# A change to a kernel

A Trainium2 kernel in Tile. Each change is traced through the code before it is run; then its result is given, and at the end why.

## The reference

~~~python
import math
import jax, jax.numpy as jnp
from jax import lax
import numpy as np
D_MODEL = 2048
BATCH = 1
SEQ = 512
DEPTH = 1
DEC_BATCH = 1
DEC_SEQ = 1024
PAST_LEN = 128
HEAD_DIM = 64
N_HEADS_A = 16
N_KV_HEADS_A = 4
GROUP_A = N_HEADS_A // N_KV_HEADS_A
WINDOW = 128
BLOCK = 128
N_HEADS_B = 8
D_A = N_HEADS_A * HEAD_DIM
D_KV_A = N_KV_HEADS_A * HEAD_DIM
D_B = N_HEADS_B * 2 * HEAD_DIM
D_MIX = D_A + D_B
SPLIT_WIDTHS = [D_A, D_KV_A, D_KV_A, D_A, D_B, D_B, D_B, D_B]
D_IN_PROJ = sum(SPLIT_WIDTHS)
SPLIT_POINTS = [int(c) for c in np.cumsum(SPLIT_WIDTHS)[:-1]]
NUM_BUCKETS = 32
MAX_DISTANCE = 128
EPS = 1e-6
kernel_name = "hymba_swa_sink_diffattn_t5bias_encoder"
def rms_norm(x, g):
    xf = x.astype(jnp.float32)
    y = xf * lax.rsqrt(jnp.mean(xf * xf, axis=-1, keepdims=True) + EPS)
    return (y * g.astype(jnp.float32)).astype(x.dtype)
def t5_bucket(rel):
    half = NUM_BUCKETS // 2
    max_exact = half // 2
    bucket = jnp.where(rel > 0, half, 0)
    n = jnp.abs(rel)
    nf = jnp.maximum(n, 1).astype(jnp.float32)
    large = max_exact + (jnp.log(nf / max_exact) / math.log(MAX_DISTANCE / max_exact)
                         * (half - max_exact)).astype(jnp.int32)
    large = jnp.minimum(large, half - 1)
    return bucket + jnp.where(n < max_exact, n, large)
def window_gqa(q, k, v, sink, rel_bias_a):
    B, S = q.shape[0], q.shape[1]
    nb = S // BLOCK
    qb = q.reshape(B, nb, BLOCK, N_KV_HEADS_A, GROUP_A, HEAD_DIM)
    pad = ((0, 0), (BLOCK, BLOCK), (0, 0), (0, 0))
    kp = jnp.pad(k, pad).reshape(B, nb + 2, BLOCK, N_KV_HEADS_A, HEAD_DIM)
    vp = jnp.pad(v, pad).reshape(B, nb + 2, BLOCK, N_KV_HEADS_A, HEAD_DIM)
    kb = jnp.concatenate([kp[:, :-2], kp[:, 1:-1], kp[:, 2:]], axis=2)
    vb = jnp.concatenate([vp[:, :-2], vp[:, 1:-1], vp[:, 2:]], axis=2)
    s = jnp.einsum('bnqhgd,bnkhd->bnhgqk', qb, kb).astype(jnp.float32) * (HEAD_DIM ** -0.5)
    qi = jnp.arange(BLOCK)[:, None]
    kj = jnp.arange(3 * BLOCK)[None, :]
    rel = kj - BLOCK - qi
    bias = rel_bias_a[t5_bucket(rel)].astype(jnp.float32)
    bias = bias.transpose(2, 0, 1).reshape(N_KV_HEADS_A, GROUP_A, BLOCK, 3 * BLOCK)
    kpos = jnp.arange(nb)[:, None] * BLOCK - BLOCK + kj
    valid = ((jnp.abs(rel) <= WINDOW)[None]
             & ((kpos >= 0) & (kpos < S))[:, None, :])
    s = jnp.where(valid[None, :, None, None], s + bias, -jnp.inf)
    sink_l = jnp.broadcast_to(sink.astype(jnp.float32).reshape(1, 1, N_KV_HEADS_A, GROUP_A, 1, 1),
                              s.shape[:-1] + (1,))
    p = jax.nn.softmax(jnp.concatenate([s, sink_l], axis=-1), axis=-1)[..., :-1]
    o = jnp.einsum('bnhgqk,bnkhd->bnqhgd', p.astype(v.dtype), vb)
    return o.reshape(B, S, D_A)
def diff_attention(q, k, v, lam, lam_init, subln_g, rel_bias_b):
    B, S = q.shape[0], q.shape[1]
    nb = S // BLOCK
    qb = q.reshape(B, nb, BLOCK, N_HEADS_B, 2, HEAD_DIM).transpose(1, 0, 2, 3, 4, 5)
    kpos = jnp.arange(S)
    scale = HEAD_DIM ** -0.5
    def one_block(args):
        qblk, n = args
        s = jnp.einsum('bqhcd,bkhcd->bhcqk', qblk, k).astype(jnp.float32) * scale
        qpos = n * BLOCK + jnp.arange(BLOCK)
        rel = kpos[None, :] - qpos[:, None]
        bias = rel_bias_b[t5_bucket(rel)].astype(jnp.float32).transpose(2, 0, 1)
        p = jax.nn.softmax(s + bias[None, :, None], axis=-1)
        pd = p[:, :, 0] - lam * p[:, :, 1]
        return jnp.einsum('bhqk,bkhe->bqhe', pd.astype(v.dtype), v)
    o = lax.map(one_block, (qb, jnp.arange(nb)))
    o = o.transpose(1, 0, 2, 3, 4).reshape(B, S, N_HEADS_B, 2 * HEAD_DIM)
    o = rms_norm(o, subln_g) * (1.0 - lam_init)
    return o.reshape(B, S, D_B)
def mixer_layer(x, layer_idx, norm_g, w_in, w_out, sink, lq1, lk1, lq2, lk2, subln_g, rel_bias):
    B, S, _ = x.shape
    h = rms_norm(x, norm_g) @ w_in
    qa, ka, va, ga, qb, kb, vb, gb = jnp.split(h, SPLIT_POINTS, axis=-1)
    oa = window_gqa(qa.reshape(B, S, N_HEADS_A, HEAD_DIM),
                    ka.reshape(B, S, N_KV_HEADS_A, HEAD_DIM),
                    va.reshape(B, S, N_KV_HEADS_A, HEAD_DIM),
                    sink, rel_bias[:, :N_HEADS_A])
    lam_init = 0.8 - 0.6 * math.exp(-0.3 * layer_idx)
    lam = (jnp.exp(jnp.sum(lq1.astype(jnp.float32) * lk1.astype(jnp.float32)))
           - jnp.exp(jnp.sum(lq2.astype(jnp.float32) * lk2.astype(jnp.float32))) + lam_init)
    ob = diff_attention(qb.reshape(B, S, N_HEADS_B, 2, HEAD_DIM),
                        kb.reshape(B, S, N_HEADS_B, 2, HEAD_DIM),
                        vb.reshape(B, S, N_HEADS_B, 2 * HEAD_DIM),
                        lam, lam_init, subln_g, rel_bias[:, N_HEADS_A:])
    mixed = jnp.concatenate([jax.nn.silu(ga) * oa, jax.nn.silu(gb) * ob], axis=-1)
    return x + mixed @ w_out
def encode(x, norm_g, w_in, w_out, sink, lambda_q1, lambda_k1, lambda_q2, lambda_k2, subln_g,
           rel_bias, final_g):
    for l in range(DEPTH):
        x = mixer_layer(x, l, norm_g[l], w_in[l], w_out[l], sink[l], lambda_q1[l], lambda_k1[l],
                        lambda_q2[l], lambda_k2[l], subln_g[l], rel_bias)
    return rms_norm(x, final_g)
def setup_inputs(seed: int = 0) -> dict:
    key = jax.random.key(seed)
    ks = jax.random.split(key, 13)
    f32 = jnp.float32
    return {
        "x_prompt": jax.random.normal(ks[0], (BATCH, SEQ, D_MODEL), f32),
        "x_sample": jax.random.normal(ks[1], (DEC_BATCH, DEC_SEQ, D_MODEL), f32),
        "norm_g": 1.0 + 0.05 * jax.random.normal(ks[2], (DEPTH, D_MODEL), f32),
        "w_in": jax.random.normal(ks[3], (DEPTH, D_MODEL, D_IN_PROJ), f32) * D_MODEL ** -0.5,
        "w_out": jax.random.normal(ks[4], (DEPTH, D_MIX, D_MODEL), f32) * D_MIX ** -0.5,
        "sink": 0.5 * jax.random.normal(ks[5], (DEPTH, N_HEADS_A), f32),
        "lambda_q1": 0.1 * jax.random.normal(ks[6], (DEPTH, HEAD_DIM), f32),
        "lambda_k1": 0.1 * jax.random.normal(ks[7], (DEPTH, HEAD_DIM), f32),
        "lambda_q2": 0.1 * jax.random.normal(ks[8], (DEPTH, HEAD_DIM), f32),
        "lambda_k2": 0.1 * jax.random.normal(ks[9], (DEPTH, HEAD_DIM), f32),
        "subln_g": 1.0 + 0.05 * jax.random.normal(ks[10], (DEPTH, 2 * HEAD_DIM), f32),
        "rel_bias": 0.1 * jax.random.normal(ks[11], (NUM_BUCKETS, N_HEADS_A + N_HEADS_B), f32),
        "final_g": 1.0 + 0.05 * jax.random.normal(ks[12], (D_MODEL,), f32),
    }
def reference(x_prompt, x_sample, norm_g, w_in, w_out, sink, lambda_q1, lambda_k1, lambda_q2,
              lambda_k2, subln_g, rel_bias, final_g):
    y_prompt = encode(x_prompt, norm_g, w_in, w_out, sink, lambda_q1, lambda_k1, lambda_q2,
                      lambda_k2, subln_g, rel_bias, final_g)
    y_sample = encode(x_sample, norm_g, w_in, w_out, sink, lambda_q1, lambda_k1, lambda_q2,
                      lambda_k2, subln_g, rel_bias, final_g)
    return (y_prompt, y_sample)
_drawn_inputs = setup_inputs
def setup_inputs(seed=0):
    import zlib
    import numpy as np
    out = dict(_drawn_inputs(seed))
    spreads = {}
    factors = {'sink': 8.0, 'lambda_q1': 6.483, 'lambda_k2': 8.0, 'subln_g': 3.083}
    for name, (base, spread) in spreads.items():
        noise = np.random.default_rng([zlib.crc32(name.encode()), seed]).standard_normal(out[name].shape)
        drawn = base * np.exp(spread * noise) if base else spread * noise
        out[name] = __import__('jax').numpy.asarray(drawn.astype(out[name].dtype))
    for name, factor in factors.items():
        out[name] = (out[name] * factor).astype(out[name].dtype)
    return out
~~~

## The kernel

This version passes the check below. Parts that the changes do not touch are left out, as marked.

~~~python
import math
from contextlib import ExitStack
import concourse.bass as bass
import concourse.tile as tile
from concourse import mybir
from concourse.masks import make_identity
from concourse._compat import with_exitstack
F32 = mybir.dt.float32
F32R = mybir.dt.float32r
AF = mybir.ActivationFunctionType
ALU = mybir.AluOpType
PSUM = bass.MemoryType.PSUM
DRAM = bass.MemoryType.DRAM
P = 128
DM = 2048
KT = DM // P
TC = 512
HB = 8
NKV = 4
GRP = 4
DH = 64
EPS = 1e-6
LAM_INIT = 0.8 - 0.6 * math.exp(-0.3 * 0)
MASKED = -1.0e30
C_QB, C_KB, C_QA, C_KA, C_GA, C_GB = 0, 8, 16, 24, 26, 34
N_FM = 42
LB = 2048
LA = 512
GAP_AS = 2.0
GAP_BS = 1.1
GAP_AP = 1.3
GAP_BP = 1.3
def raw(ap):
    return ap.bitcast(F32)
@with_exitstack
def kernel_body(
    ctx: ExitStack,
    tc: tile.TileContext,
    xt_p: bass.AP,
# ... lines 40 to 56 left out
):
    nc = tc.nc
    V, S, T = nc.vector, nc.scalar, nc.tensor
    dma = nc.sync.dma_start
    const = ctx.enter_context(tc.tile_pool(name="const", bufs=1))
    dram = ctx.enter_context(tc.tile_pool(name="dram", bufs=1, space=DRAM))
    ident = const.tile([P, P], F32, name="ident")
    make_identity(nc, ident)
    ones = const.tile([P, P], F32, name="ones")
    nc.gpsimd.memset(ones, 1.0)
    ones_r = const.tile([P, P], F32R, name="ones_r")
    V.tensor_copy(ones_r, ones)
    eps = const.tile([P, 1], F32, name="eps")
    nc.gpsimd.memset(eps, EPS)
    ng = const.tile([P, KT], F32, name="ng")
    dma(out=ng, in_=norm_g)
    fg = const.tile([P, KT], F32, name="fg")
    sg = const.tile([P, 1], F32, name="sg")
    nsink = const.tile([P, 4 * NKV], F32, name="nsink")
    lamv = const.tile([P, 2], F32, name="lamv")
    lsum = const.tile([P, 2], F32, name="lsum")
    def constants():
        dma(out=fg, in_=final_g)
        dma(out=sg, in_=subln_g)
        V.tensor_scalar(out=sg, in0=sg, scalar1=0.5 * (1.0 - LAM_INIT), scalar2=None, op0=ALU.mult)
        dma(out=nsink, in_=sink.to_broadcast([P, 4 * NKV]))
        V.tensor_scalar(out=nsink, in0=nsink, scalar1=-1.0, scalar2=None, op0=ALU.mult)
        nc.gpsimd.memset(lamv, 1.0)
        with tc.tile_pool(name="lam", bufs=1) as lp:
            lin = lp.tile([P, 4, DH], F32, name="lin")
            for n, src in enumerate((lq1, lk1, lq2, lk2)):
                dma(out=lin[:, n, :], in_=src.to_broadcast([P, DH]))
            lprod = lp.tile([P, DH], F32, name="lprod")
# ... lines 90 to 94 left out
        S.activation(out=lsum, in_=lsum, func=AF.Exp)
        V.tensor_tensor(out=lamv[:, 1:2], in0=lsum[:, 0:1], in1=lsum[:, 1:2], op=ALU.subtract)
        V.tensor_scalar(out=lamv[:, 1:2], in0=lamv[:, 1:2], scalar1=LAM_INIT, scalar2=None, op0=ALU.add)
    rep_a = [dram.tile([P, LA], F32, name=f"rep_a{h}") for h in range(16)]
    rep_b = [dram.tile([P, LB], F32, name=f"rep_b{h}") for h in range(HB)]
    def bias_rows(psp, pool):
        constants()
        yield
        rb = const.tile([33, 24], F32, name="rb")
        nc.gpsimd.memset(rb[32:33], MASKED)
        dma(out=rb[0:32], in_=rel_bias)
        row_a = dram.tile([16, LA], F32, name="row_a")
        row_b = dram.tile([HB, LB], F32, name="row_b")
        for n in range(1 + LB // TC):
            oh = pool.tile([P, TC], F32, name="xr")
            dma(out=oh[0:33], in_=oh_a if n == 0 else oh_b[:, (n - 1) * TC:n * TC])
            m, heads = (16, rb[:, 0:16]) if n == 0 else (HB, rb[:, 16:24])
            ps = psp.tile([P, 512], F32, name="pp")
            T.matmul(ps[0:m, :], lhsT=heads, rhs=oh[0:33], start=True, stop=True)
            o = ev.tile([P, TC], F32, name="o", bufs=2)
            V.tensor_copy(o[0:m], ps[0:m, :])
            dma(out=row_a if n == 0 else row_b[:, (n - 1) * TC:n * TC], in_=o[0:m])
            yield
        for h in range(16):
            dma(out=rep_a[h], in_=row_a[h:h + 1, :].to_broadcast([P, LA]))
            yield
        for h in range(HB):
            dma(out=rep_b[h], in_=row_b[h:h + 1, :].to_broadcast([P, LB]))
            yield
    def toeplitz(rep, length, start, width):
        flat = rep.rearrange("a b -> (a b)")[P - 1:P - 1 + P * (length - 1)]
        return flat.rearrange("(p l) -> p l", l=length - 1)[:, start - P + 1:start - P + 1 + width]
# ... lines 127 to 129 left out
    def make_batch(nm, xt, yt, ntok, normed):
        b = Record()
        b.nm, b.xt, b.yt, b.n, b.normed = nm, xt, yt, ntok, normed
        b.nch = ntok // TC
        b.nb = ntok // P
        b.fm = [dram.tile([P, ntok], F32, name=f"fm_{nm}{c}") for c in range(N_FM)]
        b.v = [dram.tile([ntok, 256], F32, name=f"v_{nm}{g}") for g in range(5)]
        b.rstd = [dram.tile([1, ntok], F32, name=f"rstd_{nm}{h}") for h in range(HB)]
        b.mix = [[dram.tile([P, TC], F32, name=f"mix_{nm}{c}_{k}") for k in range(KT)] for c in range(b.nch)]
        return b
    bs = make_batch("s", xt_s, yt_s, 1024, False)
    bp_ = make_batch("p", xt_p, yt_p, 512, True)
    act = ctx.enter_context(tc.tile_pool(name="act", bufs=KT))
    ev = ctx.enter_context(tc.tile_pool(name="ev", bufs=2))
    nrm = ctx.enter_context(tc.tile_pool(name="nrm", bufs=1))
    def sum_squares(acc, t, first):
        sq = ev.tile([P, TC], F32, name="sq", bufs=2)
        S.activation(out=acc if first else sq, in_=t, func=AF.Square)
        if not first:
            V.tensor_tensor(out=acc, in0=acc, in1=sq, op=ALU.add)
    def rsqrt_mean(dst, src, n):
        S.activation(out=dst, in_=src, func=AF.Sqrt, scale=1.0 / n, bias=eps)
        V.reciprocal(out=dst, in_=dst)
    def rstd_of(acc, psp):
        ps = psp.tile([P, 512], F32, name="pp")
        for t in range(TC // P):
            T.matmul(ps[:, t:t + 1], lhsT=acc[:, t * P:(t + 1) * P], rhs=ones[:, 0:1], start=True, stop=True)
        rc = nrm.tile([P, TC // P], F32, name="rc", bufs=3)
        rsqrt_mean(rc, ps[:, 0:TC // P], DM)
        ps = psp.tile([P, 512], F32, name="pp")
        for t in range(TC // P):
            T.matmul(ps[:, t * P:(t + 1) * P], lhsT=rc[:, t:t + 1].to_broadcast([P, P]), rhs=ident, start=True, stop=True)
        return rc, ps
    def norm_of(b, acc, psp, pool):
        rc, ps = rstd_of(acc, psp)
        rb = pool.tile([P, TC], F32, name="rb_", bufs=2)
        V.tensor_copy(rb, ps)
        b.norms.append((rc, rb))
    def fetch(b, c, k, pool):
        xr = pool.tile([P, TC], F32, name="xr")
        dma(out=xr, in_=b.xt[k * P:(k + 1) * P, c * TC:(c + 1) * TC])
        return xr
    def new_chunk():
        ch = Record()
        ch.hi, ch.lo = [], []
        return ch
    def split_x(ch, xr, k, pool, scale=None):
        hi = pool.tile([P, TC], F32R, name="hi")
        lo = pool.tile([P, TC], F32R, name="lo")
        if scale is None:
            S.copy(out=hi, in_=xr)
            V.tensor_tensor(out=lo, in0=xr, in1=raw(hi), op=ALU.subtract)
        else:
            S.activation(out=hi, in_=xr, func=AF.Copy, scale=scale)
            V.scalar_tensor_tensor(out=lo, in0=xr, scalar=scale, in1=raw(hi), op0=ALU.mult, op1=ALU.subtract)
        ch.hi.append(hi)
        ch.lo.append(lo)
    def load_mix(b, c, pool):
        ch = new_chunk()
        for k in range(KT):
            hi = pool.tile([P, TC], F32R, name="hi")
            lo = pool.tile([P, TC], F32R, name="lo")
            dma(out=raw(lo), in_=b.mix[c][k])
            S.copy(out=hi, in_=raw(lo))
            V.tensor_tensor(out=lo, in0=raw(lo), in1=raw(hi), op=ALU.subtract)
            ch.hi.append(hi)
            ch.lo.append(lo)
        return ch
    def weights(src, wp, before=None):
        a, c = src.shape[1], src.shape[2]
        wr = wp.tile([P, a, c], F32, name="wr")
        dma(out=wr, in_=src)
        if before:
            before()
        wh = wp.tile([P, a, c], F32R, name="wh")
        S.copy(out=wh, in_=wr)
        wl = wp.tile([P, a, c], F32R, name="wl")
        V.tensor_tensor(out=wl, in0=wr, in1=raw(wh), op=ALU.subtract)
        return wh, wl
    def project(chs, w, psp, wp):
        ps = [psp.tile([P, 512], F32, name="pp") for _ in chs]
        for part in range(4):
            wh, wl = weights(w[:, 4 * part:4 * part + 4, :], wp)
            for j in range(4):
                k = 4 * part + j
                for n, ch in enumerate(chs):
                    T.matmul(ps[n], lhsT=wh[:, j, :], rhs=ch.hi[k], start=(k == 0), stop=False)
                    T.matmul(ps[n], lhsT=wh[:, j, :], rhs=ch.lo[k], start=False, stop=False)
                for n, ch in enumerate(chs):
                    T.matmul(ps[n], lhsT=wl[:, j, :], rhs=ch.hi[k], start=False, stop=(k == KT - 1))
                yield len(chs) * 3 * 0.216
        return ps
    def in_fm(b, chs, c, psp, wp):
        ps = yield from project(chs, w_fm[c], psp, wp)
        gate = c >= C_GA
        f = 0.125 if c < C_KB or C_QA <= c < C_KA else 1.0
        for n, ch in enumerate(chs):
            o = ev.tile([P, TC], F32, name="o", bufs=2)
            h = ps[n]
            if not b.normed:
                V.scalar_tensor_tensor(out=o, in0=h, scalar=f, in1=b.norms[n][1], op0=ALU.mult, op1=ALU.mult)
                h = o
            elif not gate:
                S.activation(out=o, in_=h, func=AF.Copy, scale=f)
            if gate:
                th = ev.tile([P, TC], F32, name="sq", bufs=2)
                S.activation(out=th, in_=h, func=AF.Tanh, scale=0.5)
                V.scalar_tensor_tensor(out=o, in0=th, scalar=1.0, in1=h, op0=ALU.add, op1=ALU.mult)
            dma(out=b.fm[c][:, n * TC:(n + 1) * TC], in_=o)
        done.add((b.nm, "fm", c))
    def in_v(b, chs, g, psp, wp, before=None):
        ps = [[psp.tile([P, 2, 256], F32, name="pp") for _ in range(2)] for _ in chs]
        for part in range(8):
            wh, wl = weights(w_v[g][:, 2 * part:2 * part + 2, :], wp, before and (lambda: before(g, part)))
            for j in range(2):
                k = 2 * part + j
                for n, ch in enumerate(chs):
                    for t in range(4):
# ... lines 248 to 253 left out
                        T.matmul(o, lhsT=ch.lo[k][:, tok], rhs=wh[:, j, :], start=False, stop=(k == KT - 1),
                                 skip_group_check=True)
                yield len(chs) * 12 * 0.109
        if before:
            before(g, 8)
        for n, ch in enumerate(chs):
            for t in range(4):
                o = ev.tile([P, 256], F32, name="ov", bufs=2)
                f = 1.0 if b.normed else b.norms[n][0][:, t:t + 1]
                S.activation(out=o, in_=ps[n][t // 2][:, t % 2, :], func=AF.Copy, scale=f)
                dma(out=b.v[g][n * TC + t * P:n * TC + (t + 1) * P, :], in_=o)
        done.add((b.nm, "v", g))
    def in_v_all(b, chs, psp, wp, before=None):
        for g in range(5):
            yield from in_v(b, chs, g, psp, wp, before)
    def in_fm_all(b, chs, psp, wp):
        order = []
        for pr in range(2):
            order += [C_KA + pr] + [C_QA + 4 * pr + j for j in range(4)] + [C_GA + 4 * pr + j for j in range(4)]
        for h in range(HB):
            order += [C_KB + h, C_QB + h, C_GB + h]
        for c in order:
            yield from in_fm(b, chs, c, psp, wp)
    def out_proj(b, c, ch, psp, wp, yp):
        y = yp.tile([P, KT, TC], F32, name="y")
        acc = yp.tile([P, TC], F32, name="acc")
        for d in range(KT):
            xr = yp.tile([P, TC], F32, name="xr", bufs=2)
            dma(out=xr, in_=b.xt[d * P:(d + 1) * P, c * TC:(c + 1) * TC])
            ps = yield from project([ch], w_o[d], psp, wp)
            V.tensor_tensor(out=y[:, d, :], in0=ps[0], in1=xr, op=ALU.add)
            sum_squares(acc, y[:, d, :], d == 0)
        _, r = rstd_of(acc, psp)
        for d in range(KT):
            V.scalar_tensor_tensor(out=y[:, d, :], in0=y[:, d, :], scalar=fg[:, d:d + 1], in1=r, op0=ALU.mult, op1=ALU.mult)
            if d % 2 == 1:
                rows = slice((d - 1) * P, (d + 1) * P)
                dma(out=b.yt[rows, c * TC:(c + 1) * TC].rearrange("(d p) t -> p d t", p=P), in_=y[:, d - 1:d + 1, :])
        yield 1.3
    def need(*keys):
        for k in keys:
            while k not in done:
                yield None
    def load_qk(at, tagname, src, n, bufs=2):
        lo = at.tile([P, n], F32R, name=f"{tagname}_lo", bufs=bufs)
        dma(out=raw(lo)[0:DH], in_=src)
        dma(out=raw(lo)[DH:P], in_=src)
        hi = at.tile([P, n], F32R, name=f"{tagname}_hi", bufs=bufs)
        S.copy(out=hi, in_=raw(lo))
        return hi, lo
    def attention_a(b, at, gap, pss, pst, pso, psp):
        n, nb = b.n, b.nb
        def load_head(kv):
            lo_rows = slice(DH, P) if kv % 2 == 0 else slice(0, DH)
            rows = slice(0, DH) if kv % 2 == 0 else slice(DH, P)
            k_hi, k_lo = load_qk(at, "k", b.fm[C_KA + kv // 2][(kv % 2) * DH:(kv % 2 + 1) * DH, :], n, 1)
            V.tensor_tensor(out=k_lo, in0=raw(k_lo), in1=raw(k_hi), op=ALU.subtract)
            vv = at.tile([P, nb, P], F32R, name="vv")
            dma(out=raw(vv)[:, :, lo_rows], in_=b.v[0][:, kv * DH:(kv + 1) * DH].rearrange("(j p) d -> p j d", p=P))
            S.copy(out=vv[:, :, rows], in_=raw(vv)[:, :, lo_rows])
            V.tensor_tensor(out=vv[:, :, lo_rows], in0=raw(vv)[:, :, lo_rows], in1=raw(vv)[:, :, rows], op=ALU.subtract)
            bias = at.tile([P, GRP, 384], F32, name="bias")
            for g in range(GRP):
                dma(out=bias[:, g, :], in_=toeplitz(rep_a[kv * GRP + g], LA, 127, 384))
            return k_hi, k_lo, vv, bias
        def load_q(kv, i):
            q_lo = at.tile([P, GRP, P], F32R, name="q_lo")
            q_hi = at.tile([P, GRP, P], F32R, name="q_hi", bufs=2)
# ... lines 322 to 328 left out
        def scores(u):
            kv, i, gp = u.at
            k_hi, k_lo, _, bias = u.head
            u.k0 = max(i - 1, 0)
            u.nk = (min(i + 1, nb - 1) - u.k0 + 1) * P
            nk, keys = u.nk, slice(u.k0 * P, u.k0 * P + u.nk)
            b0 = (u.k0 - i + 1) * P
            ns = nsink[:, kv * GRP + 2 * gp:kv * GRP + 2 * gp + 2]
            nm = at.tile([P, 2], F32, name="nm", bufs=3)
            z = at.tile([P, 2], F32, name="z", bufs=3)
            t = u.t = at.tile([P, 2, 384], F32, name="t", bufs=3)
            s = pss.tile([P, 2, 512], F32, name="s")
            for g in range(2):
                qt = u.q[:, 2 * gp + g, :]
                T.matmul(s[:, g, 0:nk], lhsT=qt, rhs=k_hi[:, keys], start=True, stop=False)
                T.matmul(s[:, g, 0:nk], lhsT=qt, rhs=k_lo[:, keys], start=False, stop=True)
            for g in range(2):
                V.tensor_tensor_reduce(
                    out=t[:, g, 0:nk], in0=s[:, g, 0:nk], in1=bias[:, 2 * gp + g, b0:b0 + nk], scale=-1.0,
                    scalar=ns[:, g:g + 1], op0=ALU.add, op1=ALU.min, accum_out=nm[:, g:g + 1],
                )
                S.activation(out=t[:, g, 0:nk], in_=t[:, g, 0:nk], func=AF.Exp, scale=-1.0,
                             bias=nm[:, g:g + 1], accum_out=z[:, g:g + 1])
            V.tensor_tensor(out=nm, in0=nm, in1=ns, op=ALU.subtract)
            S.activation(out=nm, in_=nm, func=AF.Exp)
            V.tensor_tensor(out=z, in0=z, in1=nm, op=ALU.add)
            V.reciprocal(out=z, in_=z)
            for g in range(2):
                V.tensor_scalar(out=t[:, g, 0:nk], in0=t[:, g, 0:nk], scalar1=z[:, g:g + 1], scalar2=None, op0=ALU.mult)
        def turn(u, j0, j1):
            if j0 == 0:
                u.ph = at.tile([P, 3, 2, P], F32R, name="ph", bufs=2)
                u.pl = at.tile([P, 3, 2, P], F32R, name="pl", bufs=2)
            tp = pst.tile([P, 2, 2, P], F32, name="tp")
            for j in range(j0, j1):
                for g in range(2):
                    T.transpose(out=tp[:, j - j0, g, :], in_=u.t[:, g, j * P:(j + 1) * P], identity=ident)
            tp = tp[:, 0:j1 - j0]
            S.copy(out=u.ph[:, j0:j1], in_=tp)
            V.tensor_tensor(out=u.pl[:, j0:j1], in0=tp, in1=raw(u.ph)[:, j0:j1], op=ALU.subtract)
        def values(u):
            kv, i, gp = u.at
            vv = u.head[2]
            lo_rows = slice(DH, P) if kv % 2 == 0 else slice(0, DH)
            rows = slice(0, DH) if kv % 2 == 0 else slice(DH, P)
            gr = (kv // 2) * GRP + 2 * gp
            o = pso.tile([P, 512], F32, name="o_ps")[:, 0:256]
            for j in range(u.nk // P):
                T.matmul(o, lhsT=vv[:, u.k0 + j, :], rhs=u.ph[:, j].rearrange("p g q -> p (g q)"), start=(j == 0), stop=False)
                T.matmul(o, lhsT=vv[:, u.k0 + j, :], rhs=u.pl[:, j].rearrange("p g q -> p (g q)"), start=False,
                         stop=(j == u.nk // P - 1))
            gt = at.tile([P, 256], F32, name="gt", bufs=2)
            for g in range(2):
                dma(out=gt[rows, g * P:(g + 1) * P], in_=b.fm[C_GA + gr + g][rows, i * P:(i + 1) * P])
            oa = at.tile([P, 256], F32, name="oa", bufs=2)
            S.copy(out=oa[rows], in_=o[lo_rows])
            V.tensor_tensor(out=oa[rows], in0=o[rows], in1=oa[rows], op=ALU.add)
            V.scalar_tensor_tensor(out=oa[rows], in0=oa[rows], scalar=0.5, in1=gt[rows], op0=ALU.mult, op1=ALU.mult)
            c, ii = i // (TC // P), i % (TC // P)
            for g in range(2):
                dma(out=b.mix[c][gr + g][rows, ii * P:(ii + 1) * P], in_=oa[rows, g * P:(g + 1) * P])
        def finish(u):
            turn(u, 0, 2)
            yield gap
            if u.nk > 2 * P:
                turn(u, 2, 3)
                yield gap
            values(u)
            yield gap
        yield from need((b.nm, "v", 0))
        prev = None
        for kv in range(NKV):
            gr = (kv // 2) * GRP
            yield from need((b.nm, "fm", C_KA + kv // 2), *((b.nm, "fm", C_QA + 2 * kv + j) for j in range(2)),
                            *((b.nm, "fm", C_GA + gr + g) for g in range(GRP)))
            loaded = load_head(kv)
            for i in range(nb):
                q = load_q(kv, i)
                for gp in range(2):
                    u = Record()
                    u.at, u.head, u.q = (kv, i, gp), loaded, q
                    scores(u)
                    yield gap
                    if prev:
                        yield from finish(prev)
                    prev = u
        yield from finish(prev)
        done.add((b.nm, "a"))
    def attention_b(b, at, gap, pss, pst, pso, psp):
        n, nb = b.n, b.nb
        nq = nb // 4
        sw = n + (nb - 1) * P
        def load_head(h):
            hd = Record()
            hd.h = h
            hd.strip = at.tile([P, sw], F32, name="strip", bufs=2)
            dma(out=hd.strip, in_=toeplitz(rep_b[h], LB, 1023 - (nb - 1) * P, sw))
            hd.ks = []
            for m in range(2):
                k_hi, k_lo = load_qk(at, "k", b.fm[C_KB + h][m * DH:(m + 1) * DH, :], n)
                V.tensor_tensor(out=k_lo, in0=raw(k_lo), in1=raw(k_hi), op=ALU.subtract)
                hd.ks.append((k_hi, k_lo))
            vg, vo = 1 + h // 2, (h % 2) * P
            hd.v_lo = at.tile([P, nb, P], F32R, name="v_lo", bufs=2)
            dma(out=raw(hd.v_lo), in_=b.v[vg][:, vo:vo + P].rearrange("(j p) d -> p j d", p=P))
            hd.v_hi = at.tile([P, nb, P], F32R, name="v_hi", bufs=2)
            S.copy(out=hd.v_hi, in_=raw(hd.v_lo))
            V.tensor_tensor(out=hd.v_lo, in0=raw(hd.v_lo), in1=raw(hd.v_hi), op=ALU.subtract)
            hd.osb = at.tile([P, n], F32, name="osb")
            return hd
        def load_q(hd, c):
            hd.qs = []
            for m in range(2):
# ... lines 442 to 445 left out
        def scores(u, m):
            if m == 0:
                u.nm = at.tile([P, 2], F32, name="nm", bufs=3)
                u.z = at.tile([P, 2], F32, name="z", bufs=3)
# ... lines 450 to 452 left out
            s = pss.tile([P, n], F32, name="s")
# ... lines 454 to 458 left out
            t = at.tile([P, n], F32, name="t", bufs=4)
# ... lines 460 to 471 left out
        def turn(u, kq):
            qi = u.i % 2
            if qi == 0:
                u.pair.pts.append((at.tile([P, 4, 2, P], F32R, name="ph", bufs=3), at.tile([P, 4, 2, P], F32R, name="pl", bufs=3)))
            tp = pst.tile([P, 4, P], F32, name="tp")
            for j in range(4):
                kk = kq * 4 + j
                T.transpose(out=tp[:, j, :], in_=u.p[0][:, kk * P:(kk + 1) * P], identity=ident)
            ph, pl = u.pair.pts[kq]
            S.copy(out=ph[:, :, qi, :], in_=tp)
            V.tensor_tensor(out=pl[:, :, qi, :], in0=tp, in1=raw(ph)[:, :, qi, :], op=ALU.subtract)
        def values(pr, part):
            c, odd = pr.i0 // 4, (pr.i0 // 2) % 2
            if part == 0 and odd == 0:
                pr.head.o = pso.tile([P, 512], F32, name="o_ps")
            oo = pr.head.o[:, odd * 256:(odd + 1) * 256]
            per = nb // 4
            for kk in range(part * per, (part + 1) * per):
                ph, pl = (x[:, kk % 4, :, :].rearrange("p a q -> p (a q)") for x in pr.pts[kk // 4])
                T.matmul(oo, lhsT=pr.head.v_hi[:, kk, :], rhs=ph, start=(kk == 0), stop=False)
                T.matmul(oo, lhsT=pr.head.v_hi[:, kk, :], rhs=pl, start=False, stop=False)
                T.matmul(oo, lhsT=pr.head.v_lo[:, kk, :], rhs=ph, start=False, stop=(kk == nb - 1))
            if part == 3 and odd == 1:
                S.copy(out=pr.head.osb[:, c * TC:(c + 1) * TC], in_=pr.head.o)
                if c == b.nch - 1:
                    post.append([6, pr.head])
        def normalise(hd):
            h = hd.h
            ssq = psp.tile([P, 512], F32, name="pp")
            for c in range(b.nch):
                sq = at.tile([P, TC], F32, name="osq")
# ... lines 503 to 506 left out
            rc = at.tile([P, nb], F32, name="rc", bufs=2)
            rsqrt_mean(rc, ssq[:, 0:nb], P)
            dma(out=b.rstd[h].rearrange("a (i p) -> p (a i)", p=P), in_=rc)
            for c in range(b.nch):
                sl = slice(c * TC, (c + 1) * TC)
                r = at.tile([P, TC], F32, name="r")
                dma(out=r, in_=b.rstd[h][:, sl].to_broadcast([P, TC]))
                gt = at.tile([P, TC], F32, name="gt")
# ... lines 515 to 519 left out
        def slot():
            for x in post:
                x[0] -= 1
            while post and post[0][0] <= 0:
                normalise(post.pop(0)[1])
            return gap
        prev, pair, ready = None, None, []
# ... lines 527 to 550 left out
        for m in range(nq):
            turn(prev, m)
            yield slot()
        ready += [(prev.pair, part) for part in range(4)]
        for x in ready:
            values(*x)
            yield slot()
        while post:
            yield slot()
        done.add((b.nm, "b"))
    def attention(b, which, gap, *banks):
        with tc.tile_pool(name=f"at_{b.nm}", bufs=1, side="right", reuse_waits="tile") as at:
            yield from which(b, at, gap, *banks)
    def drive(main, side):
        owed = 0.0
        live = [main, side]
        stuck = [False, False]
        while any(live):
            n = 0 if live[0] and (owed > 0 or not live[1]) else 1
            if live[1 - n] and (not live[n] or stuck[n]):
                n = 1 - n
            assert not stuck[n] or not stuck[1 - n]
            try:
                c = next(live[n])
            except StopIteration:
                live[n] = None
                stuck = [False, False]
                continue
            if c is None:
                stuck[n] = True
            else:
                stuck[1 - n] = False
                owed = owed + c if n else max(owed - c, -1.0)
    def run(g):
        for _ in g:
            pass
    ps_pool = lambda name, bufs: tc.tile_pool(name=name, bufs=bufs, space=PSUM, reuse_waits="tile")
    w_pool = lambda name, bufs: tc.tile_pool(name=name, bufs=bufs, reuse_waits="tile")
    with tc.tile_pool(name="act2", bufs=KT, side="right", reuse_waits="tile") as act2, w_pool("wp1", 2) as wp:
        with tc.tile_pool(name="xraw1", bufs=8, side="right", reuse_waits="tile") as xraw, ps_pool("psv", 8) as psp:
            chs = [new_chunk(), new_chunk()]
            accs = [xraw.tile([P, TC], F32, name="acc", bufs=2) for _ in chs]
            bs.norms = []
            bias = bias_rows(psp, xraw)
            def before(g, part):
                if g > 0:
                    next(bias, None)
                    return
                if part == 8:
                    for n in range(2):
                        norm_of(bs, accs[n], psp, nrm)
                    return
                for k in (2 * part, 2 * part + 1):
                    for n in range(2):
                        xr = fetch(bs, n, k, xraw)
                        split_x(chs[n], xr, k, (act, act2)[n], ng[:, k:k + 1])
                        sum_squares(accs[n], xr, k == 0)
            run(in_v_all(bs, chs, psp, wp, before))
            run(bias)
        with ps_pool("psp1", 4) as psp, ps_pool("pss1", 1) as pss, ps_pool("pst1", 1) as pst, ps_pool("pso1", 1) as pso, \
                ExitStack() as held:
            bp_.norms = []
            raws = []
            def side():
                yield from attention(bs, attention_a, GAP_AS, pss, pst, pso, psp)
                xraw = held.enter_context(tc.tile_pool(name="xraw2", bufs=KT, side="right", reuse_waits="tile"))
                acc = xraw.tile([P, TC], F32, name="acc", bufs=1)
                for k in range(KT):
                    raws.append(fetch(bp_, 0, k, xraw))
                    sum_squares(acc, raws[k], k == 0)
                    yield 1.0
                norm_of(bp_, acc, psp, xraw)
                for k in range(KT):
                    V.scalar_tensor_tensor(out=raws[k], in0=raws[k], scalar=ng[:, k:k + 1], in1=bp_.norms[0][1],
                                           op0=ALU.mult, op1=ALU.mult)
                    yield 1.0
            drive(in_fm_all(bs, chs, psp, wp), side())
            ch_p = new_chunk()
            for k in range(KT):
                split_x(ch_p, raws[k], k, act)
    with w_pool("wp2", 3) as wp, ps_pool("psp2", 2) as psp, ps_pool("pss2", 2) as pss, ps_pool("pst2", 1) as pst, \
            ps_pool("pso2", 1) as pso:
        def main():
            yield from in_v_all(bp_, [ch_p], psp, wp)
            yield from in_fm_all(bp_, [ch_p], psp, wp)
            yield from need(("s", "a"), ("s", "b"))
            with tc.tile_pool(name="yp", bufs=1, reuse_waits="tile") as yp:
                for c in range(2):
                    ch = load_mix(bs, c, act)
                    yield from out_proj(bs, c, ch, psp, wp, yp)
                yield from need(("p", "a"), ("p", "b"))
                with tc.tile_pool(name="act3", bufs=KT, side="right", reuse_waits="tile") as act3:
                    ch = load_mix(bp_, 0, act3)
                    yield from out_proj(bp_, 0, ch, psp, wp, yp)
        def side():
            yield from attention(bs, attention_b, GAP_BS, pss, pst, pso, psp)
            yield from attention(bp_, attention_a, GAP_AP, pss, pst, pso, psp)
            yield from attention(bp_, attention_b, GAP_BP, pss, pst, pso, psp)
        drive(main(), side())
_OUTS = [(2048, 512), (2048, 1024)]
def _buckets(rel):
    import numpy as np
    n = np.abs(rel)
    large = 8 + sum((n >= t).astype(np.int64) for t in (12, 16, 23, 32, 46, 64, 91))
    return np.where(rel > 0, 16, 0) + np.where(n < 8, n, large)
# ... lines 656 to 660 left out
    rows = np.arange(33)[:, None]
# ... lines 662 to 698 left out
def kernel(**inputs):
# ... lines 700 to 706 left out
    for name, v in _layout(inputs).items():
        v = _np.ascontiguousarray(v)
        arrays[f"in_{name}_dram"] = v
        args.append(nc.dram_tensor(f"in_{name}_dram", v.shape, _mybir.dt.from_np(v.dtype), kind="ExternalInput").ap())
    for i, shape in enumerate(_OUTS):
        args.append(nc.dram_tensor(f"out_{i}_dram", shape, F32, kind="ExternalOutput").ap())
# ... lines 713 to 717 left out
~~~

## The check

Each version is built for the chip and then run in the instruction-level simulator with its race detector on. The run must end, and the outputs must be finite and agree with the reference within bounds. A version can fail by a data race, a semaphore race, a deadlock, NaN or inf, wrong values, a read of memory that it has not written, or a refusal by the build. The simulator fills memory that was never written with NaN and refuses most reads of bytes that still belong to an earlier tile. Tile gives a tile its slot at its first write; tiles of one tag take their slots in the order in which the code first writes them, while other ready work may be reordered; a deadlock over slots is found when the kernel is built.

## Change 1, to the kernel above

~~~diff
--- before.py
+++ after.py
@@ -26,9 +26,11 @@
 N_FM = 42
 LB = 2048
 LA = 512
-GAP_AS = 2.0
-GAP_BS = 1.1
-GAP_AP = 1.3
+LATE = 4
+WR = [3]
+GAP_AS = 2.1
+GAP_BS = 1.05
+GAP_AP = 1.7
 GAP_BP = 1.3
 def raw(ap):
     return ap.bitcast(F32)
@@ -142,29 +144,34 @@
     act = ctx.enter_context(tc.tile_pool(name="act", bufs=KT))
     ev = ctx.enter_context(tc.tile_pool(name="ev", bufs=2))
     nrm = ctx.enter_context(tc.tile_pool(name="nrm", bufs=1))
+    def square(t, pool):
+        sq = pool.tile([P, TC], F32, name="sq")
+        S.activation(out=sq, in_=t, func=AF.Square)
+        return sq
     def sum_squares(acc, t, first):
-        sq = ev.tile([P, TC], F32, name="sq", bufs=2)
-        S.activation(out=acc if first else sq, in_=t, func=AF.Square)
-        if not first:
-            V.tensor_tensor(out=acc, in0=acc, in1=sq, op=ALU.add)
+        if first:
+            S.activation(out=acc, in_=t, func=AF.Square)
+        else:
+            V.tensor_tensor(out=acc, in0=acc, in1=square(t, ev), op=ALU.add)
     def rsqrt_mean(dst, src, n):
         S.activation(out=dst, in_=src, func=AF.Sqrt, scale=1.0 / n, bias=eps)
         V.reciprocal(out=dst, in_=dst)
-    def rstd_of(acc, psp):
+    def rstd_cols(acc, psp):
         ps = psp.tile([P, 512], F32, name="pp")
         for t in range(TC // P):
             T.matmul(ps[:, t:t + 1], lhsT=acc[:, t * P:(t + 1) * P], rhs=ones[:, 0:1], start=True, stop=True)
         rc = nrm.tile([P, TC // P], F32, name="rc", bufs=3)
         rsqrt_mean(rc, ps[:, 0:TC // P], DM)
+        return rc
+    def rstd_rows(rc, psp, pool=None, **kw):
         ps = psp.tile([P, 512], F32, name="pp")
         for t in range(TC // P):
             T.matmul(ps[:, t * P:(t + 1) * P], lhsT=rc[:, t:t + 1].to_broadcast([P, P]), rhs=ident, start=True, stop=True)
-        return rc, ps
-    def norm_of(b, acc, psp, pool):
-        rc, ps = rstd_of(acc, psp)
-        rb = pool.tile([P, TC], F32, name="rb_", bufs=2)
+        if pool is None:
+            return ps
+        rb = pool.tile([P, TC], F32, name="rb", **kw)
         V.tensor_copy(rb, ps)
-        b.norms.append((rc, rb))
+        return rb
     def fetch(b, c, k, pool):
         xr = pool.tile([P, TC], F32, name="xr")
         dma(out=xr, in_=b.xt[k * P:(k + 1) * P, c * TC:(c + 1) * TC])
@@ -186,6 +193,7 @@
         ch.lo.append(lo)
     def load_mix(b, c, pool):
         ch = new_chunk()
+        yield ch
         for k in range(KT):
             hi = pool.tile([P, TC], F32R, name="hi")
             lo = pool.tile([P, TC], F32R, name="lo")
@@ -194,10 +202,10 @@
             V.tensor_tensor(out=lo, in0=raw(lo), in1=raw(hi), op=ALU.subtract)
             ch.hi.append(hi)
             ch.lo.append(lo)
-        return ch
+            yield
     def weights(src, wp, before=None):
         a, c = src.shape[1], src.shape[2]
-        wr = wp.tile([P, a, c], F32, name="wr")
+        wr = wp.tile([P, a, c], F32, name="wr", bufs=WR[0])
         dma(out=wr, in_=src)
         if before:
             before()
@@ -206,9 +214,11 @@
         wl = wp.tile([P, a, c], F32R, name="wl")
         V.tensor_tensor(out=wl, in0=wr, in1=raw(wh), op=ALU.subtract)
         return wh, wl
-    def project(chs, w, psp, wp):
+    def project(chs, w, psp, wp, along=iter(()), ahead=iter(())):
         ps = [psp.tile([P, 512], F32, name="pp") for _ in chs]
         for part in range(4):
+            for _ in range(4):
+                next(ahead, None)
             wh, wl = weights(w[:, 4 * part:4 * part + 4, :], wp)
             for j in range(4):
                 k = 4 * part + j
@@ -217,6 +227,8 @@
                     T.matmul(ps[n], lhsT=wh[:, j, :], rhs=ch.lo[k], start=False, stop=False)
                 for n, ch in enumerate(chs):
                     T.matmul(ps[n], lhsT=wl[:, j, :], rhs=ch.hi[k], start=False, stop=(k == KT - 1))
+                if k >= 4 and k % 2 == 0:
+                    next(along, None)
                 yield len(chs) * 3 * 0.216
         return ps
     def in_fm(b, chs, c, psp, wp):
@@ -227,7 +239,7 @@
             o = ev.tile([P, TC], F32, name="o", bufs=2)
             h = ps[n]
             if not b.normed:
-                V.scalar_tensor_tensor(out=o, in0=h, scalar=f, in1=b.norms[n][1], op0=ALU.mult, op1=ALU.mult)
+                V.scalar_tensor_tensor(out=o, in0=h, scalar=f, in1=b.rb[n], op0=ALU.mult, op1=ALU.mult)
                 h = o
             elif not gate:
                 S.activation(out=o, in_=h, func=AF.Copy, scale=f)
@@ -259,7 +271,7 @@
         for n, ch in enumerate(chs):
             for t in range(4):
                 o = ev.tile([P, 256], F32, name="ov", bufs=2)
-                f = 1.0 if b.normed else b.norms[n][0][:, t:t + 1]
+                f = 1.0 if b.normed else b.rc[n][:, t:t + 1]
                 S.activation(out=o, in_=ps[n][t // 2][:, t % 2, :], func=AF.Copy, scale=f)
                 dma(out=b.v[g][n * TC + t * P:n * TC + (t + 1) * P, :], in_=o)
         done.add((b.nm, "v", g))
@@ -274,22 +286,26 @@
             order += [C_KB + h, C_QB + h, C_GB + h]
         for c in order:
             yield from in_fm(b, chs, c, psp, wp)
-    def out_proj(b, c, ch, psp, wp, yp):
-        y = yp.tile([P, KT, TC], F32, name="y")
-        acc = yp.tile([P, TC], F32, name="acc")
+    def out_proj(b, c, mix, psp, wp, yp, before):
+        y = []
+        ch = next(mix)
+        acc = yp.tile([P, TC], F32, name="acc", bufs=1)
         for d in range(KT):
             xr = yp.tile([P, TC], F32, name="xr", bufs=2)
             dma(out=xr, in_=b.xt[d * P:(d + 1) * P, c * TC:(c + 1) * TC])
-            ps = yield from project([ch], w_o[d], psp, wp)
-            V.tensor_tensor(out=y[:, d, :], in0=ps[0], in1=xr, op=ALU.add)
-            sum_squares(acc, y[:, d, :], d == 0)
-        _, r = rstd_of(acc, psp)
-        for d in range(KT):
-            V.scalar_tensor_tensor(out=y[:, d, :], in0=y[:, d, :], scalar=fg[:, d:d + 1], in1=r, op0=ALU.mult, op1=ALU.mult)
-            if d % 2 == 1:
-                rows = slice((d - 1) * P, (d + 1) * P)
-                dma(out=b.yt[rows, c * TC:(c + 1) * TC].rearrange("(d p) t -> p d t", p=P), in_=y[:, d - 1:d + 1, :])
-        yield 1.3
+            ps = yield from project([ch], w_o[d], psp, wp, before, mix)
+            y.append(yp.tile([P, TC], F32, name="y", bufs=KT))
+            V.tensor_tensor(out=y[d], in0=ps[0], in1=xr, op=ALU.add)
+            sum_squares(acc, y[d], d == 0)
+        def finish(spread):
+            rc = rstd_cols(acc, psp)
+            yield
+            r = rstd_rows(rc, psp, nrm if spread else None, bufs=2)
+            for d in range(KT):
+                yield
+                V.scalar_tensor_tensor(out=y[d], in0=y[d], scalar=fg[:, d:d + 1], in1=r, op0=ALU.mult, op1=ALU.mult)
+                dma(out=b.yt[d * P:(d + 1) * P, c * TC:(c + 1) * TC], in_=y[d])
+        return finish
     def need(*keys):
         for k in keys:
             while k not in done:
@@ -337,14 +353,13 @@
             nm = at.tile([P, 2], F32, name="nm", bufs=3)
             z = at.tile([P, 2], F32, name="z", bufs=3)
             t = u.t = at.tile([P, 2, 384], F32, name="t", bufs=3)
-            s = pss.tile([P, 2, 512], F32, name="s")
             for g in range(2):
+                s = pss.tile([P, 512], F32, name="s")
                 qt = u.q[:, 2 * gp + g, :]
-                T.matmul(s[:, g, 0:nk], lhsT=qt, rhs=k_hi[:, keys], start=True, stop=False)
-                T.matmul(s[:, g, 0:nk], lhsT=qt, rhs=k_lo[:, keys], start=False, stop=True)
-            for g in range(2):
+                T.matmul(s[:, 0:nk], lhsT=qt, rhs=k_hi[:, keys], start=True, stop=False)
+                T.matmul(s[:, 0:nk], lhsT=qt, rhs=k_lo[:, keys], start=False, stop=True)
                 V.tensor_tensor_reduce(
-                    out=t[:, g, 0:nk], in0=s[:, g, 0:nk], in1=bias[:, 2 * gp + g, b0:b0 + nk], scale=-1.0,
+                    out=t[:, g, 0:nk], in0=s[:, 0:nk], in1=bias[:, 2 * gp + g, b0:b0 + nk], scale=-1.0,
                     scalar=ns[:, g:g + 1], op0=ALU.add, op1=ALU.min, accum_out=nm[:, g:g + 1],
                 )
                 S.activation(out=t[:, g, 0:nk], in_=t[:, g, 0:nk], func=AF.Exp, scale=-1.0,
@@ -387,16 +402,18 @@
             c, ii = i // (TC // P), i % (TC // P)
             for g in range(2):
                 dma(out=b.mix[c][gr + g][rows, ii * P:(ii + 1) * P], in_=oa[rows, g * P:(g + 1) * P])
-        def finish(u):
-            turn(u, 0, 2)
-            yield gap
-            if u.nk > 2 * P:
-                turn(u, 2, 3)
+        def follow(prev, last):
+            if last:
+                values(last)
                 yield gap
-            values(u)
-            yield gap
+            if prev:
+                turn(prev, 0, 2)
+                yield gap
+                if prev.nk > 2 * P:
+                    turn(prev, 2, 3)
+                    yield gap
         yield from need((b.nm, "v", 0))
-        prev = None
+        prev = last = None
         for kv in range(NKV):
             gr = (kv // 2) * GRP
             yield from need((b.nm, "fm", C_KA + kv // 2), *((b.nm, "fm", C_QA + 2 * kv + j) for j in range(2)),
@@ -409,10 +426,10 @@
                     u.at, u.head, u.q = (kv, i, gp), loaded, q
                     scores(u)
                     yield gap
-                    if prev:
-                        yield from finish(prev)
-                    prev = u
-        yield from finish(prev)
+                    yield from follow(prev, last)
+                    prev, last = u, prev
+        yield from follow(prev, last)
+        yield from follow(None, prev)
         done.add((b.nm, "a"))
     def attention_b(b, at, gap, pss, pst, pso, psp):
         n, nb = b.n, b.nb
@@ -421,7 +438,7 @@
         def load_head(h):
             hd = Record()
             hd.h = h
-            hd.strip = at.tile([P, sw], F32, name="strip", bufs=2)
+            hd.strip = at.tile([P, sw], F32, name="strip", bufs=b.nch)
             dma(out=hd.strip, in_=toeplitz(rep_b[h], LB, 1023 - (nb - 1) * P, sw))
             hd.ks = []
             for m in range(2):
@@ -558,9 +575,11 @@
         while post:
             yield slot()
         done.add((b.nm, "b"))
-    def attention(b, which, gap, *banks):
-        with tc.tile_pool(name=f"at_{b.nm}", bufs=1, side="right", reuse_waits="tile") as at:
-            yield from which(b, at, gap, *banks)
+    ps_pool = lambda name, bufs, side="right": tc.tile_pool(name=name, bufs=bufs, side=side, space=PSUM, reuse_waits="tile")
+    def attention(b, which, gap, s_bufs, t_bufs, psp):
+        with tc.tile_pool(name=f"at_{b.nm}", bufs=1, side="right", reuse_waits="tile") as at, \
+                ps_pool(f"pss_{b.nm}", s_bufs) as pss, ps_pool(f"pst_{b.nm}", t_bufs) as pst, ps_pool(f"pso_{b.nm}", 1) as pso:
+            yield from which(b, at, gap, pss, pst, pso, psp)
     def drive(main, side):
         owed = 0.0
         live = [main, side]
@@ -584,68 +603,72 @@
     def run(g):
         for _ in g:
             pass
-    ps_pool = lambda name, bufs: tc.tile_pool(name=name, bufs=bufs, space=PSUM, reuse_waits="tile")
     w_pool = lambda name, bufs: tc.tile_pool(name=name, bufs=bufs, reuse_waits="tile")
     with tc.tile_pool(name="act2", bufs=KT, side="right", reuse_waits="tile") as act2, w_pool("wp1", 2) as wp:
-        with tc.tile_pool(name="xraw1", bufs=8, side="right", reuse_waits="tile") as xraw, ps_pool("psv", 8) as psp:
+        with tc.tile_pool(name="xraw1", bufs=9, side="right", reuse_waits="tile") as xraw, ps_pool("psv", 8, "left") as psp:
             chs = [new_chunk(), new_chunk()]
             accs = [xraw.tile([P, TC], F32, name="acc", bufs=2) for _ in chs]
-            bs.norms = []
             bias = bias_rows(psp, xraw)
+            squares = []
             def before(g, part):
                 if g > 0:
                     next(bias, None)
                     return
+                late = squares[:] if part == 8 else squares[:-LATE]
+                del squares[:len(late)]
+                for n, sq in late:
+                    V.tensor_tensor(out=accs[n], in0=accs[n], in1=sq, op=ALU.add)
                 if part == 8:
-                    for n in range(2):
-                        norm_of(bs, accs[n], psp, nrm)
+                    bs.rc = [rstd_cols(acc, psp) for acc in accs]
                     return
                 for k in (2 * part, 2 * part + 1):
                     for n in range(2):
                         xr = fetch(bs, n, k, xraw)
                         split_x(chs[n], xr, k, (act, act2)[n], ng[:, k:k + 1])
-                        sum_squares(accs[n], xr, k == 0)
+                        if k == 0:
+                            sum_squares(accs[n], xr, True)
+                        else:
+                            squares.append((n, square(xr, xraw)))
             run(in_v_all(bs, chs, psp, wp, before))
             run(bias)
-        with ps_pool("psp1", 4) as psp, ps_pool("pss1", 1) as pss, ps_pool("pst1", 1) as pst, ps_pool("pso1", 1) as pso, \
-                ExitStack() as held:
-            bp_.norms = []
+            bs.rb = [rstd_rows(rc, psp, nrm, bufs=2) for rc in bs.rc]
+        with ps_pool("psp1", 4, "left") as psp, ExitStack() as held:
             raws = []
             def side():
-                yield from attention(bs, attention_a, GAP_AS, pss, pst, pso, psp)
+                yield from attention(bs, attention_a, GAP_AS, 2, 1, psp)
                 xraw = held.enter_context(tc.tile_pool(name="xraw2", bufs=KT, side="right", reuse_waits="tile"))
                 acc = xraw.tile([P, TC], F32, name="acc", bufs=1)
                 for k in range(KT):
                     raws.append(fetch(bp_, 0, k, xraw))
                     sum_squares(acc, raws[k], k == 0)
                     yield 1.0
-                norm_of(bp_, acc, psp, xraw)
+                rb = rstd_rows(rstd_cols(acc, psp), psp, xraw, bufs=1)
                 for k in range(KT):
-                    V.scalar_tensor_tensor(out=raws[k], in0=raws[k], scalar=ng[:, k:k + 1], in1=bp_.norms[0][1],
+                    V.scalar_tensor_tensor(out=raws[k], in0=raws[k], scalar=ng[:, k:k + 1], in1=rb,
                                            op0=ALU.mult, op1=ALU.mult)
                     yield 1.0
             drive(in_fm_all(bs, chs, psp, wp), side())
             ch_p = new_chunk()
             for k in range(KT):
                 split_x(ch_p, raws[k], k, act)
-    with w_pool("wp2", 3) as wp, ps_pool("psp2", 2) as psp, ps_pool("pss2", 2) as pss, ps_pool("pst2", 1) as pst, \
-            ps_pool("pso2", 1) as pso:
+    WR[0] = 4
+    with w_pool("wp2", 3) as wp, ps_pool("psp2", 2, "left") as psp:
         def main():
             yield from in_v_all(bp_, [ch_p], psp, wp)
             yield from in_fm_all(bp_, [ch_p], psp, wp)
             yield from need(("s", "a"), ("s", "b"))
             with tc.tile_pool(name="yp", bufs=1, reuse_waits="tile") as yp:
+                left = iter(())
                 for c in range(2):
-                    ch = load_mix(bs, c, act)
-                    yield from out_proj(bs, c, ch, psp, wp, yp)
+                    left = (yield from out_proj(bs, c, load_mix(bs, c, act), psp, wp, yp, left))(True)
                 yield from need(("p", "a"), ("p", "b"))
                 with tc.tile_pool(name="act3", bufs=KT, side="right", reuse_waits="tile") as act3:
-                    ch = load_mix(bp_, 0, act3)
-                    yield from out_proj(bp_, 0, ch, psp, wp, yp)
+                    mix = load_mix(bp_, 0, act3)
+                    run((yield from out_proj(bp_, 0, mix, psp, wp, yp, left))(False))
         def side():
-            yield from attention(bs, attention_b, GAP_BS, pss, pst, pso, psp)
-            yield from attention(bp_, attention_a, GAP_AP, pss, pst, pso, psp)
-            yield from attention(bp_, attention_b, GAP_BP, pss, pst, pso, psp)
+            yield from attention(bs, attention_b, GAP_BS, 2, 1, psp)
+            yield from attention(bp_, attention_a, GAP_AP, 3, 2, psp)
+            yield from attention(bp_, attention_b, GAP_BP, 3, 2, psp)
         drive(main(), side())
 _OUTS = [(2048, 512), (2048, 1024)]
 def _buckets(rel):
~~~

### Trace

**Step 1. The diff, in order.**
- Constants: `LATE = 4`, `WR = [3]`, new gap numbers (emission interleaving only).
- `square` uses tag `sq` of the given pool. `rstd_of`/`norm_of` become `rstd_cols` (tag `rc`) and `rstd_rows` (tag `rb`, or the PSUM tile itself).
- `load_mix` becomes a generator.
- `weights`: `wr` gets its own `bufs`.
- `project`: new `along` and `ahead`.
- `out_proj`: sixteen `y` tiles, and a returned `finish` generator.
- `attention_a`: one-bank `s` per `g`; `values` is deferred by one more unit.
- `strip` gets `bufs=b.nch`.
- PSUM pools for attention open inside `attention`, on the right.
- `xraw1` grows to 9; delayed square sums; `bs.rc`, `bs.rb`.
- `main`/`side` are rewired.

**Step 2. Delayed squares.**
Does every square reach `accs`, and does tag `sq` of `xraw1` have slots? Part 0: the list is empty; k=0 writes both `accs` through `sum_squares(..., True)`; k=1 appends 2. Part 1: `squares[:-4]` of 2 is empty; 4 more gives 6. Part 2: 2 are added and removed, 4 remain, 4 more gives 8. Parts 3 to 7 retire 4 and append 4. Part 8 takes all 8. That is 2+4·5+8 = 30 = 2·15 squares, plus the two firsts. At most 8 are live against 9 slots, and each retiring add precedes the new squares.

**Step 3. `bs.rc` and `bs.rb` before first use.**
`before(g, 8)` sets `bs.rc` ahead of `f = ... b.rc[n][:, t:t + 1]` in the same call, at g=0. `bs.rb` is made after `run(bias)`, still inside `psv`, before `in_fm_all`. The `rc` tag has 3 slots: two for `bs`, one for the prompt. `rb` in `nrm` has 2, both held through `in_fm` for `bs`; the prompt's copy goes to `xraw2`. `b.norms` has no printed reader left.

**Step 4. `load_mix` with `project`.**
`ch = next(mix)` yields the empty record. Each part pulls four times, so at part 0 `ch.hi` has entries 0..3, and at part 3 it has 0..15. Matmul k=4·part+j always finds its entry. For d>0 the generator is exhausted and `next(ahead, None)` does nothing. Chunk 1 reuses the 16 `hi`/`lo` slots; every reader of chunk 0 was emitted before its d=0. No index runs ahead.

**Step 5. `finish` beside the next chunk.**
`along` is pulled at k=4,6,...,14, six times per d. Chunk 1, d=0: `rc`; `rstd_rows`; then y0..y3. d=1: y4..y9. d=2: y10..y15. New `y[0]` is first written after d=0, when old y0 has its multiply and DMA emitted; new `y[1]` follows old y9. The new `acc` is first written after d=0's `project`, and the old one was read at k=4. `y` and `acc` are closure variables of separate calls. The last chunk runs `run(...(False))` to the end; its `r` is the only PSUM tensor input of the multiply, which the Trainium skill allows on VectorE.

Does `psp2` with two `pp` slots jam? `project` holds one; `rstd_cols`, `rstd_rows` and `normalise` each take one and release it through consumers that need no later `pp`. Beside `project`, one free slot serves them in turn; `in_v` holds both slots, and a `normalise` emitted beside it waits until that group is copied out, which needs nothing of `normalise`.

**Step 6. PSUM banks.**
Phase 1: 4 left + 2 (`s`) + 1 + 1 = 8. Phase 2, sample `attention_b`: `s` is 1024 fp32 = 2 banks, ×2 = 4, plus 1, 1, and 2 left = 8. Prompt: 3+2+1+2 = 8. Attention pools close in reverse order before the next opens on that side.

**Step 7. Deferred `values` in `attention_a`.**
u0: nothing follows; u1: turn(u0); u2: values(u0), turn(u1). The tail does values(last), turn(prev), then values(prev). Live `t`: two of three. `values(last)` precedes `turn(prev)`, so `ph`/`pl` fit in two.

At a kv change `load_head` is emitted while two old units still need `vv`, which has one slot. Is that a cycle? The new `vv` write waits for values of both old units. Those need their own `t`, `tp`, `ph`, `pl`, `o_ps`, `gt`, `oa`, all ahead in tag order of anything waiting on the new `vv`. The intervening `scores` need new k, bias and q, whose old readers were all in emitted scores. `turn` of the first new unit needs `t` only. The new `vv` is needed first by the new unit's `values`, later in every tag. Ready work may pass the waiting load, so no cycle closes.

**Step 8. `strip` with one slot (prompt).**
The loop and the body of `scores` in `attention_b` are partly left out. Could an early `load_head` block? `k_hi`/`k_lo` have two slots and each head fills both through `for m in range(2)`, so a new head's k already waits for all of the old head's score matmuls. If the strip is read only in `scores`, as the printed code suggests, its wait is for the vector work on those same scores, which needs no new head's data.

**Step 9. SBUF in bytes.**
Base: const 1952, act 65536, ev 10240, nrm 4192 = 81920.
- Phase 1, in_v: + act2 65536 + wp1 7·2048 = 14336 + xraw1 (9+9+2)·2048 = 40960 gives 202752; `lam` adds 1280.
- Phase 1, attention: 81920+65536+14336 = 161792. at_s: k 8192, vv 4096, bias 6144, q 6144, nm/z 192, t 9216, ph/pl 12288, gt/oa 4096 = 50368. Total 212160 against about 212,800: about 670 spare. `load_q` is partly left out; an unseen tile there would matter.
- xraw2: 18·2048 = 36864, below 50368.
- Phase 2 left: 81920 + wp2 10·2048 = 102400. Sample `attention_b`: strip 15360, k 16384, v 16384, osb 4096, t 16384, ph/pl 24576, normalise tiles about 6144, q probably 8192, small 256, making 107776 and 210176 in all. Hidden lines keep this approximate.
- Prompt `attention_b` beside `yp` (38912): 141312 + about 69376 = 210688. A second strip of 3584 would exceed the limit, which fits `bufs=b.nch`.
- act3: 141312+65536 = 206848.

**Step 10. Python control.**
`done.add` and the closing of `at_p` happen in one `next`, so `act3` opens on the right only after it is gone. `WR[0] = 4` is set before `wp2` is used. `rstd_rows(rc, psp, None, bufs=2)` ignores its keywords and returns `ps`.

**Step 11. Weighing.**
No fault was found in ordering, indices or slots. The riskiest access is `vv` at a kv change, closed by `follow` emitting old values ahead of any consumer of the new tile. The remaining risk is space: about 670 spare bytes with `load_q` partly unseen. The forecast is a pass.

Verdict before the run: it passes the check (chance of passing: 82 in 100).

### Result

The version passed the check.

## Why change 1 passed

A near version gave wrong values:

~~~text
output 0 (1, 512, 2048): relative error 5.026e-06 (under 2e-2 is asked for); farthest at (0, 419, 247): -0.37051549553871155 for -0.3704792857170105
output 1 (1, 1024, 2048): relative error 2.280e-01 (under 2e-2 is asked for); farthest at (0, 171, 135): 1.6631419658660889 for 0.1846005767583847
~~~

From that version to this one:

~~~diff
--- before.py
+++ after.py
@@ -615,5 +615,5 @@
                     next(bias, None)
                     return
-                late = squares if part == 8 else squares[:-LATE]
+                late = squares[:] if part == 8 else squares[:-LATE]
                 del squares[:len(late)]
                 for n, sq in late:
~~~

The place most easily broken is the retiring of delayed squares in `before`. At part 8, `late` must hold the remaining squares after `del squares[:len(late)]` has emptied the list. `late = squares[:] if part == 8 else squares[:-LATE]` makes a copy, so the loop still has entries to add to `accs`.

The near version wrote `late = squares`. That is a second name for the same list, so the `del` emptied `late` too, and the loop at part 8 added nothing. Earlier parts were unharmed, because a slice is already a new list. By hand, eight entries remain after part 7: k = 12 to 15 for both chunks. So each sample sum lacked 4 of its 16 terms. With random inputs the sum is near three quarters, and `bs.rc` near 1/sqrt(0.75), about 1.15 times too large.

The message fits. Output 1, the sample, is off by 2.280e-01. Output 0, the prompt, is at 5.026e-06, since its sum goes through `sum_squares` in `side`, without the list. The passing version gathers 2 + 5·4 + 8 = 30 delayed squares plus the two first ones, which is 32 = 2·16. The deciding rule is Python list aliasing in the code; nothing about the chip enters.

The trace in hindsight. The forecast was right. Step 2 decided it: its hand run, with part 8 taking all 8 and 30 squares in all, recounts correctly. It did not say that this needs `squares[:]` to be a copy, and step 11 named `vv` as the riskiest access instead.

Step 7 is false in "`turn` of the first new unit needs `t` only": `turn` also takes `u.ph`, `u.pl` and `tp`. The two `ph`/`pl` slots suffice, because `values(last)` is emitted before `turn(prev)`. It is also false that the new `vv` is first needed by the new unit's `values`, and step 11 repeats this in "ahead of any consumer of the new tile": `load_head` itself reads the new tile in its `S.copy` and `V.tensor_tensor`, both emitted before the `values` of the two old units. Those two instructions wait along with the load, and the old units' work needs neither of them, so no cycle closes.

Step 8 rested on left-out lines of `scores`; step 9 rested on guessed sizes for `normalise` and the queries, and on an unseen part of `load_q`. The pass settles that the program fits in space and builds without a slot deadlock.

To carry over. When a change queues work in a Python list and drains it with `del` before looping over what it took, check at the flushing call that the taken list is a copy and not another name for the queue, and count that every term reaches the sum.
